# A change to a kernel

A Trainium2 kernel in Tile. Each change is traced through the code before it is run; then its result is given, and at the end why.

## The inputs

From the reference program:

~~~python
D_MODEL = 1024
BATCH = 1
SEQ = 1024
DEPTH = 1
DEC_BATCH = 8
DEC_SEQ = 8
PAST_LEN = 256
PAGE_SIZE = 128
RET_HEADS = 4
RET_DK = 128
RET_DV = 256
RET_QK = RET_HEADS * RET_DK
RET_V = RET_HEADS * RET_DV
RET_CHUNK = 128
ROPE_BASE = 10000.0
POOL_WINDOWS = (2, 4, 8, 16)
POOL_GROUPS = 4
POOL_GDIM = 128
POOL_WIDTH = POOL_GROUPS * POOL_GDIM
POOL_BUF = 15
NSA_HEADS = 8
NSA_KV_HEADS = 2
NSA_GROUP = NSA_HEADS // NSA_KV_HEADS
NSA_DH = 64
NSA_WIDTH = NSA_HEADS * NSA_DH
NSA_KV = NSA_KV_HEADS * NSA_DH
L_CMP = 32
L_SEL = 64
N_SEL = 16
WINDOW = 512
Q_BLOCK = 128
FORCE_SCORE = 1e4
N_BUCKETS = 32
MAX_DIST = 128
EPS = 1e-6
IN_SIZES = (RET_QK, RET_QK, RET_V, RET_V,
            POOL_WIDTH, POOL_WIDTH,
            NSA_WIDTH, NSA_KV, NSA_KV, NSA_KV, NSA_KV, NSA_KV, NSA_KV, 3 * NSA_HEADS, NSA_WIDTH,
            3 * D_MODEL)
D_IN = sum(IN_SIZES)
kernel_name = "hybrid_retention_pool_nsa_decoder_step"
~~~

The reference program's inputs, by name, type and shape:

~~~text
x_prompt: float32 [1, 1024, 1024]
x_sample: float32 [8, 8, 1024]
state_ret: float32 [1, 8, 4, 128, 256]
state_pool: float32 [1, 8, 15, 512]
cache_win: float32 [1, 8, 256, 2, 2, 64]
cache_cmp: float32 [1, 20, 128, 2, 2, 64]
cache_sel: float32 [1, 20, 128, 2, 2, 64]
page_table: int32 [8, 2]
norm_gain: float32 [1, 1024]
w_in: float32 [1, 1024, 8984]
w_pool: float32 [1, 4, 128, 128]
pool_scale: float32 [1, 512]
pe_cmp: float32 [1, 32, 2, 2, 64]
w_ck: float32 [1, 64, 64]
w_cv: float32 [1, 64, 64]
w_br_a: float32 [1, 1024, 1024]
w_br_b: float32 [1, 512, 1024]
w_br_c: float32 [1, 512, 1024]
w_out: float32 [1, 1024, 1024]
rel_bias: float32 [32, 8]
final_gain: float32 [1024]
~~~

## The kernel

This version passes the check below. Parts that the changes do not touch are left out, as marked.

~~~python
# ... lines 1 to 6 stand in the diff
import concourse.tile as tile
from concourse import mybir
F32 = mybir.dt.float32
F16 = mybir.dt.float16
BF16 = mybir.dt.bfloat16
I32 = mybir.dt.int32
AF = mybir.ActivationFunctionType
ALU = mybir.AluOpType
PSUM = bass.MemoryType.PSUM
DRAM = bass.MemoryType.DRAM
P = 128
NTOK = 1088
# ... lines 19 to 25 stand in the diff
NHL, NPT = 2, 2
A_S, A_TR, A_PJ, A_O = 4, 1, 2, 1
R_PJ, R_SA, R_SB = 3, 2, 3
N_DMA, K_DMA, Q_DMA = 3, 2, 1
POOL_ORDER = (3, 2, 1, 0)
TILES = (0, 1, 2, 3, 4, 5, 6, 8, 7)
NSTAGE = 5
# ... lines 33 to 38 left out
IWS = 1.0 / 64.0
# ... lines 40 to 43 left out
C_PU = 3072
C_PG = 3584
C_NQ = 4096
C_KV = 4608
C_NG = 5400
C_MG = 5912
# ... lines 50 to 54 left out
def shape_constants():
# ... lines 56 to 72 left out
    rope = np.zeros((NTOK, 2, P), np.float64)
# ... lines 74 to 95 left out
    pc = np.zeros((P, 4, 16), np.float64)
    for g, w in enumerate((2, 4, 8, 16)):
        pc[:, g, :] = 1.0 / np.minimum(np.arange(16) + 1, w)
    c["c_pcnt"] = pc.astype(f32)
    return c
class Kern:
    def __init__(self, ctx, tc, d, stage=99):
# ... lines 103 to 108 left out
        self.wq = tc.nc.sync
        self.wn, self.wp3 = {}, None
        self.post = None
    def nm(self, s):
        self.n += 1
        return f"{s}_{self.n}"
    def pool(self, es, name, bufs=1, space=None, side=None):
        kw = {"reuse_waits": "tile"}
        if space is not None:
            kw["space"] = space
        if side is not None:
            kw["side"] = side
        return es.enter_context(self.tc.tile_pool(name=name, bufs=bufs, **kw))
    def run(self):
        ctx = self.ctx
        right = ExitStack()
        self.setup(ctx)
        with ExitStack() as es:
            self.kvstore(es)
            with ExitStack() as e1:
# ... lines 129 to 135 stand in the diff
                self.pjb = A_PJ
                self.wq = self.nc.scalar
                self.eq = self.nc.scalar
                self.egd = self.dr.tile([N_EARLY, P, NTOK], F32, name="egd")
                deque(self.silu_c(sp, self.gc, C_NG, ps, self.wng), 0)
                fill = chain(self.silu_c(sp, self.ga[0], C_RG, ps), self.early_gates(sp, ps, range(N_FILL)))
                self.prompt_attention(sp, ps, fill)
                with self.tc.issue_after(self.after.ins):
                    deque(fill, 0)
                self.wq = self.eq = self.nc.sync
        self.wp3 = self.pool(right, "wpipe3", side="right")
        if GA2 < 8:
            self.ga.append(self.pool(right, "gate2", side="right").tile([P, 8 - GA2, 17, 2, 64], F16, name="ga2"))
        with ExitStack() as eo:
            self.smc = self.pool(eo, "smc")
# ... lines 151 to 157 stand in the diff
                pool = self.pooling(es, ps)
                next(pool)
# ... lines 160 to 166 stand in the diff
        n = self.wn[tag] = self.wn.get(tag, -1) + 1
        if self.wp3 and n % 3 == 2:
            return self.wp3.tile(shape, dtype, tag=tag, name=self.nm(tag), bufs=1)
        return self.wp.tile(shape, dtype, tag=tag, name=self.nm(tag), bufs=2)
    def wsplit(self, hi, lo, raw):
# ... lines 172 to 178 stand in the diff
        for src in srcs:
            n = src.shape[0]
# ... lines 181 to 188 stand in the diff
        nc = self.nc
        n = sum(x[1] for x in cols)
        hi, lo = out or [pool.tile([P, 8, n], F16, tag=tag + x, name=self.nm(tag + x), bufs=bufs) for x in "hl"]
        w = self.d["w_in"][0]
        for k in range(8):
            if between and k == 4:
                between()
            if 3 <= k < 3 + len(spare):
                raw = spare[k - 3]
            else:
                raw = self.wtile([P, 1024], F32, "raw")
            o = 0
            for c0, m in cols:
                nc.sync.dma_start(raw[:, o:o + m], w[k * P:(k + 1) * P, c0:c0 + m])
                o += m
            self.wsplit(hi[:, k, :], lo[:, k, :], raw[:, :n])
        return hi, lo
    def proj_t(self, out, hi, lo, t, c0, n):
        nc = self.nc
        m = self.tm(t)
        if t == 8:
            return self.cols2(out, self.xh[:, :, 1024:NTOK], self.xl[:, :, 1024:NTOK], hi, lo, c0, n)
        for k in range(8):
            xh = self.xh[:, k, t * P:t * P + m]
            xl = self.xl[:, k, t * P:t * P + m]
            nc.tensor.matmul(out, xh, hi[:, k, c0:c0 + n], start=(k == 0), stop=False)
            nc.tensor.matmul(out, xh, lo[:, k, c0:c0 + n], start=False, stop=False)
            nc.tensor.matmul(out, xl, hi[:, k, c0:c0 + n], start=False, stop=(k == 7))
    def cols2(self, out, xh, xl, hi, lo, c0, n):
        nc = self.nc
        n2 = n // 2
        for k in range(8):
            for a, b, c in ((xh, hi, 0), (xh, lo, 1), (xl, hi, 2)):
                for s in range(2):
                    cs = slice(c0 + s * n2, c0 + s * n2 + n2)
                    nc.tensor.matmul(out[s * 64:s * 64 + 64, :n2], a[:, k, :], b[:, k, cs],
                                     start=(k == 0 and c == 0), stop=(k == 7 and c == 2), tile_position=(0, s * 64))
    def proj_c(self, out, hi, lo, s0, n, ks=range(8)):
        nc = self.nc
        for k in ks:
            xh = self.xh[:, k, s0:s0 + n]
            xl = self.xl[:, k, s0:s0 + n]
            nc.tensor.matmul(out, hi[:, k, :], xh, start=(k == 0), stop=False)
            nc.tensor.matmul(out, hi[:, k, :], xl, start=False, stop=False)
            nc.tensor.matmul(out, lo[:, k, :], xh, start=False, stop=(k == 7))
    def evac(self, out, c0, ps, n, m):
        nc = self.nc
        if m == P:
            nc.scalar.activation(out[:, c0:c0 + n], ps[:, :n], AF.Copy, scale=IWS)
            return
        for s in range(2):
            nc.scalar.activation(out[:64, c0 + s * (n // 2):c0 + (s + 1) * (n // 2)], ps[s * 64:s * 64 + 64, :n // 2],
                                 AF.Copy, scale=IWS)
# ... lines 242 to 244 left out
    def setup(self, es):
        nc, d = self.nc, self.d
        self.cp = self.pool(es, "const")
        self.pp = self.pool(es, "persist")
        self.wp = self.pool(es, "wpipe")
        self.dr = self.pool(es, "scratch", space=DRAM)
        cp = self.cp
        self.ident = cp.tile([P, P], F32, name="ident")
        self.id16 = cp.tile([P, P], F16, name="id16")
# ... lines 254 to 261 stand in the diff
        x = xp.tile([P, 1024], F32, tag="x", name=self.nm("x"), bufs=2)
        src = d["x_sample"].rearrange("b t c -> (b t) c") if t == 8 else d["x_prompt"][0, t * P:(t + 1) * P, :]
        if t == 0:
            nc.sync.dma_start(x[:, :512], src[:, :512])
            nc.sync.dma_start(x[:, 512:], src[:, 512:])
            nc.sync.dma_start(gain, d["norm_gain"].broadcast_to([P, 1024]))
            nc.sync.dma_start(self.ident, d["c_ident"])
            nc.sync.dma_start(self.a4, d["c_a4"])
            nc.vector.tensor_copy(self.id16, self.ident)
        else:
            nc.sync.dma_start(x[:m], src)
        xs = xp.tile([P, 1024], F32, tag="xs", name=self.nm("xs"), bufs=2)
        ss = xp.tile([P, 2], F32, tag="ss", name=self.nm("ss"), bufs=2)
        cuts = (slice(0, 512), slice(512, 1024)) if t == 0 else (slice(0, 1024),)
        if t == 0:
            for i, c in enumerate(cuts):
                nc.scalar.activation(xs[:, c], x[:, c], AF.Square, accum_out=ss[:, i:i + 1])
            nc.vector.tensor_tensor(ss[:, 0:1], ss[:, 0:1], ss[:, 1:2], op=ALU.add)
# ... lines 280 to 284 left out
        if t >= N_DMA:
            xd = xp.tile([P, 2, 1024], F16, tag="xd", name=self.nm("xd"), bufs=1)
            nc.scalar.copy(xd[:m, 0], xs[:m])
            nc.gpsimd.tensor_tensor(xd[:m, 1], xs[:m], xd[:m, 0], op=ALU.subtract)
            for a, dst in enumerate((self.xh, self.xl)):
                nc.sync.dma_start_transpose(dst[:, :, t * P:t * P + m], xd[:m, a])
            return
        for q in range(2):
            tp = ps.tile([P, 4, P], F32, tag="tk", name=self.nm("tp"), bufs=2)
            for k in range(4):
                kk = q * 4 + k
                nc.tensor.transpose(tp[:, k, :m], xs[:m, kk * P:(kk + 1) * P], self.ident[:m, :m])
            hi = self.xh[:, q * 4:q * 4 + 4, t * P:t * P + m]
            lo = self.xl[:, q * 4:q * 4 + 4, t * P:t * P + m]
            nc.scalar.copy(hi, tp[:, :, :m])
            nc.vector.tensor_tensor(lo, tp[:, :, :m], hi, op=ALU.subtract)
    def rsqrt(self, out, ss, scale):
        nc = self.nc
        m = out.shape[0]
        nc.vector.tensor_scalar(out, ss, scale, 1e-6, op0=ALU.mult, op1=ALU.add)
        nc.gpsimd.tensor_tensor(out, out, self.half[:m], op=ALU.pow)
    def kvstore(self, es):
        self.ac = self.pool(es, "attc")
# ... lines 308 to 320 left out
        pp = self.pp
        self.kns = pp.tile([P, 4, 64], F16, name="kns")
        self.vns = pp.tile([P, 2, 2, 64], F16, name="vns")
        self.qsd = self.dr.tile([P, 2, 8, 64], F16, name="qsd")
        self.gates = pp.tile([P, 4, 3], F32, name="gates")
        self.pm = pp.tile([P, 2], F32, name="pm")
        self.wckd = pp.tile([P, 2, 64], F32, name="wckd")
        self.wcvd = pp.tile([P, 64], F32, name="wcvd")
        self.btab = self.dr.tile([8, NY], F32, name="btab")
    def bias_tables(self, bp, ps):
# ... lines 331 to 337 left out
        for s in range(4):
            oh.append(bp.tile([33, 512], F32, tag="oh", name=self.nm("oh"), bufs=4))
# ... lines 340 to 376 left out
    def phase_kv(self, es):
        nc, d = self.nc, self.d
        wk = self.pool(es, "kvw")
        kp = self.pool(es, "kvp", bufs=2)
        bp = self.pool(es, "bp", bufs=2, side="right")
        ps = self.pool(es, "kps", bufs=1, space=PSUM)
        gain = kp.tile([P, 1024], F32, name="gain", bufs=1)
        self.norm_tile(kp, ps, gain, 0)
        nq = [wk.tile([P, 8, 512], F16, name="nq" + x) for x in "hl"]
        spare = [x.rearrange("p k c -> p (k c)").bitcast(F32)[:, o:o + 1024] for x in nq for o in (0, 1024)]
        kh, kl = self.load_t(wk, [(C_KV, 792)], "kv", 1, spare=spare, between=lambda: self.norm_tile(kp, ps, gain, 1))
        cmt = kp.tile([P, 2, 32], F32, name="cmt", bufs=1)
        for n in range(NT + 1):
            if n == 0:
                qh, ql = self.load_t(wk, [(C_NQ, 512)], "nq", 1, out=nq)
# ... lines 392 to 395 left out
            if n < NT:
                self.kv_tile(kp, bp, ps, kh, kl, cmt, TILES[n])
# ... lines 398 to 403 left out
            if n == 7:
                self.wng = self.load_c(d["w_in"][0][:, C_NG:C_NG + P])
    def cmp_prompt(self, kp, ps, cmt):
# ... lines 407 to 410 left out
        for g in range(2):
            gr = slice(g * 64, g * 64 + 64)
            kc = ps.tile([P, 32], F32, tag="kc", name=self.nm("kc"), bufs=2)
            nc.tensor.matmul(kc, self.wckd[gr].rearrange("p a c -> p (a c)"), cmt[gr, 0, :], start=True, stop=True)
            nc.scalar.copy(self.kcst[:, g, 0, :], kc)
            nc.vector.tensor_tensor(self.kcst[:, g, 1, :], kc, self.kcst[:, g, 0, :], op=ALU.subtract)
            vc = ps.tile([P, 64], F32, tag="kc", name=self.nm("vc"), bufs=2)
            nc.tensor.matmul(vc, cmr[gr].rearrange("p a c -> p (a c)"), self.wcvd[gr], start=True, stop=True)
            for r in range(4):
                rr = slice(r * 32, r * 32 + 32)
                nc.scalar.copy(self.vbd[rr, g, 0, r, :], vc[rr])
                nc.vector.tensor_tensor(self.vbd[rr, g, 1, r, :], vc[rr], self.vbd[rr, g, 0, r, :], op=ALU.subtract)
    def kv_tile(self, kp, bp, ps, kh, kl, cmt, t):
# ... lines 424 to 426 left out
        pa = ps.tile([P, 512], F32, tag="pj", name=self.nm("pj"), bufs=3)
        self.proj_t(pa, kh, kl, t, 0, 512)
        self.evac(kvz, 0, pa, 512, m)
        pb = ps.tile([P, 512], F32, tag="pj", name=self.nm("pj"), bufs=3)
        self.proj_t(pb[:, :280], kh, kl, t, 512, 280)
        self.evac(kvz, 512, pb, 280, m)
        rows = slice(t * P, (t + 1) * P)
        if t < 8:
            dst = lambda n, r: od[n][0, 0, r].rearrange("s a g c -> s (a g c)")
# ... lines 436 to 439 left out
        else:
            dst = lambda n: od[n][0].rearrange("b s a g c -> (b s) (a g c)")
# ... lines 442 to 447 left out
        for br in range(2):
# ... lines 449 to 576 left out
    def head_probs(self, i, r, sc, sp):
        nc = self.nc
        s, nm, l = sc
        ns, nw, np_ = self.cuts(i)
        turned = [None, None]
        for br, c0, d0, c1 in ((1, ns, ns, ns + nw), (0, 0, np_, ns)):
            c0, d0, c1 = c0 * P, d0 * P, c1 * P
# ... lines 584 to 620 left out
    def cmp_attention(self, i, sp, ps):
# ... lines 622 to 631 left out
        st = sp.tile([P, 4, 8], F32, tag="st", name=self.nm("st"))
# ... lines 633 to 641 left out
        pc = sp.tile([P, 2, 2, P], F16, tag="pc", name=self.nm("pc"), bufs=1)
# ... lines 643 to 657 left out
    def head_scores(self, i, g, r, sp, ps):
# ... lines 659 to 667 left out
        s = sp.tile([P, 1664], F32, tag="S", name=self.nm("S"), bufs=3)
        st = sp.tile([P, 8], F32, tag="hst", name=self.nm("hst"), bufs=4)
        pn = ps.tile([P, 2, 256], F32, tag="s", name=self.nm("pn"), bufs=A_S)
        for br in range(2):
# ... lines 672 to 677 left out
        for br in range(2):
# ... lines 679 to 689 left out
        for c in range(nfs):
# ... lines 691 to 695 left out
            src, dst = (2, 4)[c], 0 if c == nfs - 1 else 4
            self.far(s[:, 512 * c:512 * c + n], pf[:, :n], cf, st[:, src:src + 1], st[:, dst:dst + 1])
        nm = sp.tile([P, 2], F32, tag="nm", name=self.nm("nm"), bufs=4)
# ... lines 699 to 721 left out
    def gated(self, dst, js, cs, src, pool, t=None):
# ... lines 723 to 740 left out
    def silu_c(self, sp, dst, c0, ps, first=None):
# ... lines 742 to 745 left out
        nxt = first or load(0)
        for j in range(nj):
            hi, lo = nxt
            if j < nj - 1:
                nxt = load(j + 1)
# ... lines 751 to 761 left out
    def sample_prep(self, rp, ps):
# ... lines 763 to 787 left out
        for b in range(2):
            pr = slice(b * 64, b * 64 + 64)
            for tt in range(4):
                c0 = (2 * tt + b) * 8
# ... lines 792 to 796 left out
        for c in range(18):
# ... lines 798 to 800 left out
            if c >= 2:
                raw = raws.pop(c - 2)
                cm = ps.tile([P, 2, 4], F32, tag="sa", name=self.nm("cms"), bufs=R_SA)
# ... lines 804 to 814 left out
            kc = ps.tile([P, 64], F32, tag="sa", name=self.nm("kc"), bufs=R_SA)
# ... lines 816 to 819 left out
            vc = ps.tile([64, 64], F32, tag="sa", name=self.nm("vc"), bufs=R_SA)
# ... lines 821 to 828 left out
    def sample_attention(self, sp, ps):
# ... lines 830 to 835 left out
        for tt in range(4):
            raws = []
            for b in range(2):
                bb = 2 * tt + b
                raw = sp.tile([P, 2, 2, 256], F32, tag="sraw", name=self.nm("sraw"), bufs=4)
# ... lines 841 to 845 left out
            ks = sp.tile([P, 2, 8, P], F16, tag="sks", name=self.nm("sks"))
# ... lines 847 to 854 left out
            s1 = ps.tile([P, 2, 256], F32, tag="sb", name=self.nm("s1"), bufs=2)
            s2 = ps.tile([P, 3, 64], F32, tag="sb", name=self.nm("s2"), bufs=2)
# ... lines 857 to 872 left out
            for br in range(2):
                nc.vector.tensor_tensor_reduce(out=s[:, br * 256:br * 256 + 256], in0=s1[:, br], in1=tcs, scale=1.0,
                                               scalar=LOW, op0=ALU.add, op1=ALU.max, accum_out=st[:, br:br + 1])
                nc.vector.tensor_tensor_reduce(out=s[:, 512 + br * 64:576 + br * 64], in0=s2[:, br], in1=tnw[:, tt],
                                               scale=1.0, scalar=st[:, br:br + 1], op0=ALU.add, op1=ALU.max,
# ... lines 878 to 892 left out
            ta = ps.tile([P, 4, P], F32, tag="st", name=self.nm("ta"), bufs=1)
            for c in range(4):
                nc.tensor.transpose(ta[:, c, :], s[:, c * P:(c + 1) * P], self.ident)
            tb = ps.tile([P, 2, P], F32, tag="st", name=self.nm("tb"), bufs=1)
# ... lines 897 to 921 left out
            to = ps.tile([P, 2, 8, 8], F32, tag="st", name=self.nm("sto"), bufs=1)
            nc.tensor.transpose(to.rearrange("p b h t -> p (b h t)"), oc.rearrange("p a c -> p (a c)"), self.ident)
            for b in range(2):
                c0 = (2 * tt + b) * 8
# ... lines 926 to 935 left out
        rp = self.pool(es, "rp", bufs=2)
# ... lines 937 to 981 left out
    def early_gates(self, sp, ps, units):
        nc = self.nc
        load = lambda e: self.load_c(self.d["w_in"][0][:, C_MG + e * P:C_MG + (e + 1) * P])
        nxt = load(units[0])
        for e in units:
            hi, lo = nxt
            if e < units[-1]:
                nxt = load(e + 1)
# ... lines 990 to 999 left out
    def ga_at(self, j):
        return (self.ga[0], j) if j < GA2 else (self.ga[1], j - GA2)
    def ret_tile(self, rp, ps, h, t, z, env):
# ... lines 1003 to 1009 left out
        cs = rope[:m, t, 0:1, :].to_broadcast([m, 2, P])
# ... lines 1011 to 1031 left out
        kh = rp.tile([P, P], F16, tag="kh", name=self.nm("kh"), bufs=3)
        kl = rp.tile([P, P], F16, tag="kl", name=self.nm("kl"), bufs=3)
        s0 = [self.ret_load(rp, h, c) for c in range(4)] if t == 8 else None
# ... lines 1035 to 1038 left out
        at = ps.tile([P, P], F32, tag="sa", name=self.nm("at"), bufs=R_SA)
# ... lines 1040 to 1066 left out
        st = rp.tile([P, 4], F32, tag="rst", name=self.nm("rst"), bufs=4)
# ... lines 1068 to 1070 left out
        nc.vector.tensor_scalar(st[:, 1:2], st[:, 0:1], c2[:, k, h:h + 1], 1e-6, op0=ALU.mult, op1=ALU.add)
        nc.gpsimd.tensor_tensor(st[:, 1:2], st[:, 1:2], self.half, op=ALU.pow)
        nc.gpsimd.tensor_tensor(st[:, 2:3], st[:, 1:2], rv[:, k, 0, h:h + 1], op=ALU.mult)
        yield
        oh = rp.tile([P, 4, P], F16, tag="oh", name=self.nm("oh"))
        of = oh.rearrange("p a c -> p (a c)")
        nc.scalar.activation(of[:, :256], ob, AF.Copy, scale=st[:, 2:3])
        nc.vector.scalar_tensor_tensor(of[:, 256:], ob, st[:, 2:3], of[:, :256], op0=ALU.mult, op1=ALU.subtract)
        ot = rp.tile([P, 4, P], F16, tag="ot", name=self.nm("ot"))
        nc.sync.dma_start_transpose(ot, of)
        yield
# ... lines 1082 to 1085 left out
    def ret_out(self, rp, ps, h, t, ot):
        nc = self.nc
        to = rp.tile([P, 2, P], F32, tag="to", name=self.nm("to"))
        nc.gpsimd.tensor_tensor(to, ot[:, 0:2], ot[:, 2:4], op=ALU.add)
        if t == 8:
            src = [self.padded(to[:, a]).rearrange("p j f t -> p f j t") for a in range(2)]
            out = rp.tile([P, 2, 64], F32, tag="to8", name=self.nm("to8"), bufs=1)
        else:
            src = out = to
        ga, j = self.ga_at(2 * h)
        self.gated(ga, slice(j, j + 2), slice(2 * t, 2 * t + self.tm(t) // 64), src, rp, out)
# ... lines 1097 to 1101 left out
    def ret_state(self, rp, ps, h, t, state, k, v, gd):
# ... lines 1103 to 1105 left out
        s = rp.tile([P, 256], F32, tag="S", name=self.nm("S"))
        if state is None:
            nc.vector.tensor_copy(s, pu)
        else:
            nc.vector.scalar_tensor_tensor(s, state[0], gd, pu, op0=ALU.mult, op1=ALU.add)
# ... lines 1111 to 1115 left out
        nc.scalar.copy(sh, s)
        nc.vector.tensor_tensor(sl, s, sh, op=ALU.subtract)
        return s, sh, sl
    def ret_load(self, rp, h, c):
        x = rp.tile([P, 2, 256], F32, tag="s0", name=self.nm("s0"), bufs=4)
        self.nc.sync.dma_start(x, self.d["state_ret"][0, 2 * c:2 * c + 2, h].rearrange("b k e -> k b e"))
        return x
    def ret_split(self, rp, x):
        xh = rp.tile([P, 2, 256], F16, tag="s0h", name=self.nm("s0h"))
        xl = rp.tile([P, 2, 256], F16, tag="s0l", name=self.nm("s0l"))
        self.nc.scalar.copy(xh, x)
        self.nc.vector.tensor_tensor(xl, x, xh, op=ALU.subtract)
        return xh, xl
    def ret_sample(self, rp, ps, h, o, qm, qh, ql, k, v, seq16, g8, states, split):
# ... lines 1130 to 1134 left out
        for f in range(2):
            r = slice(32 * f, 32 * f + 32)
            km = rp.tile([96, 4, P], F16, tag="km", name=self.nm("km"))
            vm = rp.tile([96, 256], F16, tag="vm", name=self.nm("vm"))
            for i, (a, b) in enumerate(((0, 0), (1, 0), (0, 1))):
                ri = slice(32 * i, 32 * i + 32)
                nc.vector.tensor_tensor(km[ri], k[a][r, None, :].to_broadcast([32, 4, P]),
                                        seq16[r, :, None].to_broadcast([32, 4, P]), op=ALU.mult)
                nc.scalar.copy(vm[ri], v[b][r])
            s0 = states[2 * f:2 * f + 2]
            pairs = split if f == 0 else [self.ret_split(rp, x) for x in s0]
            sh, sl = [[x[i][:, b] for x in pairs for b in range(2)] for i in range(2)]
            for i, (a, s) in enumerate(((0, sh), (0, sl), (1, sh))):
# ... lines 1148 to 1150 left out
            for c in range(2):
                b0 = 4 * f + 2 * c
                pu = ps.tile([P, 2, 256], F32, tag="sa", name=self.nm("su"), bufs=R_SA)
                for b in range(2):
                    nc.tensor.matmul(pu[:, b], km[:, 2 * c + b], vm, start=True, stop=True)
                nc.vector.scalar_tensor_tensor(s0[c], s0[c], g8, pu, op0=ALU.mult, op1=ALU.add)
                nc.gpsimd.dma_start(d["o_ret_s"][0, b0:b0 + 2, h].rearrange("b k e -> k b e"), s0[c])
    def pooling(self, es, ps):
        nc, d = self.nc, self.d
        bp = self.pool(es, "plc")
        wp = self.pool(es, "plw", bufs=2)
# ... lines 1162 to 1174 left out
        for q in range(5):
            if q < 4:
                dds[q] = self.pool_sums(POOL_ORDER[q], wp, ps, pcnt, sb, op, os_)
            if q == 0:
                yield
# ... lines 1180 to 1183 left out
    def pool_sums(self, g, wp, ps, pcnt, sb, op, os_):
        nc, d = self.nc, self.d
        w = 2 << g
        hi, lo = self.load_c(d["w_in"][0][:, C_PU + g * P:C_PU + g * P + P]) if g != POOL_ORDER[0] else self.wpu
# ... lines 1188 to 1190 left out
        for s0, n in KSEG:
            pj = ps.tile([P, 512], F32, tag="pj", name=self.nm("pj"), bufs=3)
            self.proj_c(pj[:, :n], hi, lo, s0, n)
            m = min(n, 1024 - s0)
            nc.scalar.activation(ue[:, 16 + s0:16 + s0 + m], pj[:, :m], AF.Copy, scale=IWS)
            if m < n:
                nc.scalar.activation(us[:, :, 15:23], pj[:, m:n].rearrange("p (b t) -> p b t", t=8), AF.Copy,
                                     scale=IWS)
# ... lines 1199 to 1211 left out
        while sh < w:
# ... lines 1213 to 1215 left out
            nc.vector.tensor_tensor(nx[:, a:], cur[:, a:], cur[:, a - sh:1040 - sh], op=ALU.add)
            nc.vector.tensor_tensor(nxs[:, :, a:], curs[:, :, a:], curs[:, :, a - sh:23 - sh], op=ALU.add)
            cur, curs, sh = nx, nxs, 2 * sh
        dd = wp.tile([P, NTOK], F32, tag="dd", name=self.nm("dd"), bufs=2)
        nc.vector.scalar_tensor_tensor(dd[:, 16:1024], cur[:, 32:1040], 1.0 / w, ue[:, 32:1040],
                                       op0=ALU.mult, op1=ALU.subtract)
        nc.vector.tensor_tensor(dd[:, 0:16], cur[:, 16:32], pcnt[:, g], op=ALU.mult)
        nc.vector.tensor_tensor(dd[:, 0:16], dd[:, 0:16], ue[:, 16:32], op=ALU.subtract)
        nc.vector.scalar_tensor_tensor(dd[:, 1024:].rearrange("p (b t) -> p b t", t=8), curs[:, :, 15:23], 1.0 / w,
                                       us[:, :, 15:23], op0=ALU.mult, op1=ALU.subtract)
        return dd
    def pool_gate(self, g, wp, ps, wpl, psc, dd):
        nc, d = self.nc, self.d
        hi, lo = self.load_c(d["w_in"][0][:, C_PG + g * P:C_PG + g * P + P])
        for s0, n in KSEG:
            pj = ps.tile([P, 512], F32, tag="pj", name=self.nm("pj"), bufs=3)
            self.proj_c(pj[:, :n], hi, lo, s0, n)
            th = wp.tile([P, 384], F32, tag="th", name=self.nm("th"), bufs=1)
            nc.scalar.activation(th[:, :n], pj[:, :n], AF.Tanh, scale=1.0 / 128)
            nc.vector.scalar_tensor_tensor(th[:, :n], th[:, :n], 1.0, pj[:, :n], op0=ALU.add, op1=ALU.mult)
            y = ps.tile([P, 384], F32, tag="pl", name=self.nm("y"), bufs=2)
            nc.tensor.matmul(y[:, :n], wpl[:, g], dd[:, s0:s0 + n], start=True, stop=True)
            nc.vector.scalar_tensor_tensor(th[:, :n], y[:, :n], psc[:, g:g + 1], th[:, :n],
                                           op0=ALU.mult, op1=ALU.mult)
            cs = slice(s0 // 64, (s0 + n) // 64)
# ... lines 1241 to 1308 stand in the diff
        nc.sync.dma_start(gain, bass.AP(tensor=fg.tensor, offset=fg.offset, ap=[[0, P], [1, 1024]]))
        xsamp = d["x_sample"].rearrange("b t c -> (b t) c")
        ysamp = d["o_y_s"].rearrange("b t c -> (b t) c")
        for t in (0, 1, 2, 3, 4, 5, 6, 8, 7):
            m = self.tm(t)
            rows = slice(t * P, t * P + P)
            x = yp.tile([P, 1024], F32, tag="x", name=self.nm("x2"))
            nc.sync.dma_start(x[:m], xsamp if t == 8 else d["x_prompt"][0, rows, :])
            y = yp.tile([P, 1024], F32, tag="y", name=self.nm("y"))
            st = yp.tile([P, 6], F32, tag="yst", name=self.nm("yst"))
# ... lines 1319 to 1325 stand in the diff
                    self.evac(y8, 0, py, n, m)
                    nc.vector.tensor_tensor(x[:m, cq], x[:m, cq], y8, op=ALU.add)
                else:
                    for k in range(8):
                        a, b = mh[:, k, rows], ml[:, k, rows]
                        nc.tensor.matmul(py[:, :n], a, woh[:, k, cq], start=(k == 0), stop=False)
                        nc.tensor.matmul(py[:, :n], a, wol[:, k, cq], start=False, stop=False)
                        nc.tensor.matmul(py[:, :n], b, woh[:, k, cq], start=False, stop=(k == 7))
                    nc.vector.scalar_tensor_tensor(x[:, cq], py[:, :n], IWS, x[:, cq], op0=ALU.mult, op1=ALU.add)
                nc.scalar.activation(y[:m, cq], x[:m, cq], AF.Square, accum_out=st[:m, q:q + 1])
                if q:
                    nc.vector.tensor_tensor(st[:m, 0:1], st[:m, 0:1], st[:m, q:q + 1], op=ALU.add)
            self.rsqrt(st[:m, 4:5], st[:m, 0:1], 1.0 / 1024)
            if t == 7:
                for c0, n in cuts[1:]:
                    nc.vector.tensor_tensor(x[:, c0:c0 + n], x[:, c0:c0 + n], gain[:, c0:c0 + n], op=ALU.mult)
            r = st[:m, 4:5]
            for q in range(2):
                cq = slice(q * 512, q * 512 + 512)
                if t == 7 and q:
                    nc.scalar.activation(y[:, cq], x[:, cq], AF.Copy, scale=r)
                else:
                    nc.vector.scalar_tensor_tensor(y[:m, cq], x[:m, cq], r, gain[:m, cq], op0=ALU.mult, op1=ALU.mult)
                dst = ysamp[:, cq] if t == 8 else d["o_y_p"][0, rows, cq]
                (nc.sync, nc.scalar)[q].dma_start(dst, y[:m, cq])
OUTS = [
# ... lines 1352 to 1354 left out
    ("o_win_p", (1, 1, 512, 2, 2, 64)), ("o_win_s", (1, 8, 264, 2, 2, 64)),
    ("o_cmp_p", (1, 1, 1024, 2, 2, 64)), ("o_cmp_s", (1, 8, 8, 2, 2, 64)),
    ("o_sel_p", (1, 1, 1024, 2, 2, 64)), ("o_sel_s", (1, 8, 8, 2, 2, 64)),
]
INS = ["x_prompt", "x_sample", "state_ret", "state_pool", "cache_win", "cache_cmp", "cache_sel", "page_table",
       "norm_gain", "w_in", "w_pool", "pool_scale", "pe_cmp", "w_ck", "w_cv", "w_br_a", "w_br_b", "w_br_c",
       "w_out", "rel_bias", "final_gain"]
# ... lines 1362 to 1368 stand in the diff
         for k, a in arrays.items()}
    for name, shape in OUTS:
        d[name] = nc.dram_tensor(name, shape, F32, kind="ExternalOutput").ap()
    with tile.TileContext(nc, schedule_with_timeline_sim=True) as tc:
        with ExitStack() as ctx:
            Kern(ctx, tc, d).run()
    r = run_bass_kernel_spmd(nc, [arrays], core_ids=[0])
    return tuple(np.asarray(r.results[0][name]) for name, _ in OUTS)
~~~

## The check

Each version is built for the chip and then run in the instruction-level simulator with its race detector on. The run must end, and the outputs must be finite and agree with the reference within bounds. A version can fail by a data race, a semaphore race, a deadlock, NaN or inf, wrong values, a read of memory that it has not written, or a refusal by the build. The simulator fills memory that was never written with NaN and refuses most reads of bytes that still belong to an earlier tile. Tile gives a tile its slot at its first write; tiles of one tag take their slots in the order in which the code first writes them, while other ready work may be reordered; a deadlock over slots is found when the kernel is built.

## Change 1, to the kernel above

~~~diff
--- before.py
+++ after.py
@@ -1,6 +1,6 @@
 import math
 from collections import deque
-from itertools import chain
+from itertools import chain, islice
 from contextlib import ExitStack
 import numpy as np
 import concourse.bass as bass
@@ -19,7 +19,8 @@
 NT = 9
 NKT = 8
 KSEG = ((0, 384), (384, 384), (768, 320))
-N_EARLY, N_FILL, GA2 = 9, 7, 4
+N_EARLY, N_FILL, GA2 = 8, 7, 4
+NBLK = 5
 FILL_A, FILL_B = 0.0, 3.6
 LAG = 2
 ND = (1, 2, 3, 4, 5, 6, 7, 8)
@@ -129,7 +130,8 @@
                 self.phase_kv(e1)
             rp = self.pool(right, "gate", side="right")
             self.ga = [rp.tile([P, GA2, 17, 2, 64], F16, name="ga")]
-            self.gc = rp.tile([P, 4, 17, 2, 64], F16, name="gc")
+            self.rp = rp
+            self.gc = rp.tile([P, 4, 17, 2, 64], F16, tag="gc", name="gc", bufs=1)
             with ExitStack() as e1:
                 sp = self.pool(e1, "attw", bufs=2)
                 ps = self.pool(e1, "aps", bufs=1, space=PSUM)
@@ -151,7 +153,8 @@
             self.pjb = R_PJ
             with ExitStack() as es:
                 self.retention(es, self.pool(es, "rps", bufs=1, space=PSUM))
-            self.gb = self.pool(right, "gbp", side="right").tile([P, 4, 17, 2, 64], F16, name="gb")
+            self.gbp = self.pool(right, "gbp", side="right")
+            self.gb = self.gbp.tile([P, 4, 17, 2, 64], F16, tag="gb", name="gb", bufs=1)
             with ExitStack() as es:
                 ps = self.pool(es, "sps", bufs=1, space=PSUM)
                 sp = self.pool(es, "smp", bufs=1)
@@ -160,7 +163,8 @@
                 self.sample_attention(sp, ps)
                 next(pool, None)
         with ExitStack() as es:
-            self.output(es, right)
+            self.output(es)
+        right.close()
         if self.post:
             self.post(self)
     def wtile(self, shape, dtype, tag):
@@ -172,7 +176,7 @@
         nc = self.nc
         nc.scalar.activation(hi, raw, AF.Copy, scale=WS)
         nc.vector.scalar_tensor_tensor(lo, raw, WS, hi, op0=ALU.mult, op1=ALU.subtract)
-    def load_c(self, *srcs):
+    def load_c(self, *srcs, out=None):
         nc = self.nc
         raw = self.wtile([P, 1024], F32, "raw")
         o = 0
@@ -181,8 +185,7 @@
             self.loaded = self.wq.dma_start(raw[:, o:o + n].rearrange("p (k c) -> p k c", c=P),
                                             src.rearrange("(k p) c -> p k c", p=P))
             o += n
-        hi = self.wtile([P, 8, P], F16, "whi")
-        lo = self.wtile([P, 8, P], F16, "wlo")
+        hi, lo = out or [self.wtile([P, 8, P], F16, x) for x in ("whi", "wlo")]
         self.wsplit(hi.rearrange("p k c -> p (k c)"), lo.rearrange("p k c -> p (k c)"), raw)
         return hi, lo
     def load_t(self, pool, cols, tag, bufs, out=None, spare=(), between=None):
@@ -254,8 +257,8 @@
         self.a4 = cp.tile([P, 4], F32, name="a4")
         self.half = cp.tile([P, 1], F32, name="half")
         nc.vector.memset(self.half, -0.5)
-        self.xh = self.pp.tile([P, 8, NTOK], F16, name="xh")
-        self.xl = self.pp.tile([P, 8, NTOK], F16, name="xl")
+        self.xh = self.pp.tile([P, 8, NTOK], F16, tag="xh", name="xh", bufs=1)
+        self.xl = self.pp.tile([P, 8, NTOK], F16, tag="xl", name="xl", bufs=1)
     def norm_tile(self, xp, ps, gain, t):
         nc, d = self.nc, self.d
         m = self.tm(t)
@@ -1241,68 +1244,168 @@
             tv = th[:, :n].rearrange("p (s c) -> p s c", c=64)
             nc.scalar.copy(self.gb[:, g, cs, 0, :], tv)
             nc.vector.tensor_tensor(self.gb[:, g, cs, 1, :], tv, self.gb[:, g, cs, 0, :], op=ALU.subtract)
-    def output(self, es, right):
+    def load_pair(self, wq, src, c0, c1):
+        nc = self.nc
+        kh = src.shape[0] // 256
+        n = kh * P
+        raw = []
+        for c in (c0, c1):
+            raw.append(self.wtile([P, 1024], F32, "raw"))
+            self.loaded = self.wq.dma_start(raw[-1][:, :2 * n].rearrange("p (k c) -> p k c", c=P),
+                                            src[:, c:c + P].rearrange("(k p) c -> p k c", p=P))
+        a11, a12, a21, a22 = [x[:, o:o + n] for x in raw for o in (0, n)]
+        s1, s2, s4 = [wq.tile([P, 512], F32, tag="ws", name=self.nm("ws"), bufs=3)[:, :n] for _ in range(3)]
+        nc.gpsimd.tensor_tensor(s1, a21, a22, op=ALU.add)
+        nc.gpsimd.tensor_tensor(s2, s1, a11, op=ALU.subtract)
+        nc.gpsimd.tensor_tensor(s4, a12, s2, op=ALU.subtract)
+        nc.gpsimd.tensor_tensor(a21, a11, a21, op=ALU.subtract)
+        for i, a in (("11", a11), ("12", a12), ("S2", s2), ("S1", s1), ("S3", a21), ("S4", s4), ("22", a22)):
+            t = self.wblock(wq)
+            self.wsplit(t[:, 0, :n], t[:, 1, :n], a)
+            yield i, t[:, :, :n].rearrange("p a (k c) -> p a k c", c=P)
+    def wblock(self, wq):
+        n = self.wn["blk"] = self.wn.get("blk", -1) + 1
+        i = n % (6 + NBLK)
+        if i < NBLK:
+            t = wq.tile([P, 8, P], F16, tag="blk", name=self.nm("blk"), bufs=NBLK)
+        else:
+            t = self.wtile([P, 8, P], F16, ("whi", "wlo")[i % 2])
+        return t.rearrange("p (a k) c -> p a (k c)", a=2)
+    def strassen(self, ps, A, B, tgt, done, between):
+        nc = self.nc
+        H, N = 544, 272
+        S = range(2)
+        def prod(a, b):
+            banks = []
+            kh = A[a].shape[2]
+            for s in S:
+                bank = ps.tile([P, 512], F32, tag="pg", name=self.nm("st"), bufs=8)[:, :N]
+                for k in range(kh):
+                    bh, bl = B(b, k, s * N, N)
+                    nc.tensor.matmul(bank, A[a][:, 0, k], bh, start=(k == 0), stop=False)
+                    nc.tensor.matmul(bank, A[a][:, 0, k], bl, start=False, stop=False)
+                    nc.tensor.matmul(bank, A[a][:, 1, k], bh, start=False, stop=(k == kh - 1))
+                banks.append(bank)
+            between()
+            return banks
+        c11, c12, c21, c22 = [[tgt[u][:, t * H + s * N:t * H + s * N + N] for s in S] for u in S for t in S]
+        def add(out, bank, x):
+            for s in S:
+                nc.vector.tensor_tensor(out[s], bank[s], x[s], op=ALU.add)
+        p = prod("11", "11")
+        for s in S:
+            nc.scalar.copy(c21[s], p[s])
+        add(c11, prod("12", "21"), c21)
+        done(0, 0, H)
+        add(c12, prod("S2", "T2"), c21)
+        add(c22, prod("S1", "T1"), c12)
+        p7 = prod("S3", "T3")
+        add(c21, p7, c12)
+        add(c12, prod("S4", "22"), c22)
+        done(0, H, H)
+        add(c22, p7, c22)
+        done(1, H, H)
+        add(c21, prod("22", "T4"), c21)
+        done(1, 0, H)
+    def right_sums(self, mp, hi, lo, new, kh=4):
+        nc = self.nc
+        H = 544
+        for k in range(kh):
+            f = mp.tile([P, 4, H], F32, tag="sg", name=self.nm("rs"), bufs=2)
+            bl = [(x[:, kk, t * H:t * H + H]) for kk, t in ((k, 0), (k, 1), (k + kh, 1), (k + kh, 0)) for x in (hi, lo)]
+            for i in range(4):
+                nc.gpsimd.tensor_tensor(f[:, i], bl[2 * i], bl[2 * i + 1], op=ALU.add)
+            for o, x, y in ((0, 1, 0), (1, 2, 1), (2, 2, 0), (3, 3, 2)):
+                nc.vector.tensor_tensor(f[:, o], f[:, x], f[:, y], op=ALU.subtract)
+            dst = [(bl[2], bl[3])] + [(x[:, 0, k], x[:, 1, k]) for x in new]
+            for i, (h, l) in enumerate(dst):
+                nc.scalar.copy(h, f[:, i])
+                nc.vector.tensor_tensor(l, f[:, i], h, op=ALU.subtract)
+        def factor(name, k, c0, n):
+            if name[0] == "T" and name != "T1":
+                x = new[{"3": 0, "2": 1, "4": 2}[name[1]]]
+                return x[:, 0, k, c0:c0 + n], x[:, 1, k, c0:c0 + n]
+            kk, t = {"11": (0, 0), "T1": (0, 1), "21": (kh, 0), "22": (kh, 1)}[name]
+            c = slice(t * H + c0, t * H + c0 + n)
+            return hi[:, kk + k, c], lo[:, kk + k, c]
+        return factor
+    def branch(self, ps, wb, src, ks, s0, n):
+        nc = self.nc
+        pb = ps.tile([P, 512], F32, tag="pg", name=self.nm("pb"), bufs=8)
+        cs = slice(s0 // 64, (s0 + n) // 64)
+        for q, k in enumerate(ks):
+            a, e = src(q)
+            bh, bl = a[:, e, cs, 0, :], a[:, e, cs, 1, :]
+            nc.tensor.matmul(pb[:, :n], wb[0][:, k], bh, start=(q == 0), stop=False)
+            nc.tensor.matmul(pb[:, :n], wb[0][:, k], bl, start=False, stop=False)
+            nc.tensor.matmul(pb[:, :n], wb[1][:, k], bh, start=False, stop=(q == len(ks) - 1))
+        return pb[:, :n]
+    def output(self, es):
         nc, d = self.nc, self.d
         mp = self.pool(es, "mrg")
         ps = self.pool(es, "ops", bufs=1, space=PSUM)
-        mh = mp.tile([P, 8, NTOK], F16, name="mh")
-        ml = mp.tile([P, 8, NTOK], F16, name="ml")
-        woh = mp.tile([P, 8, 1024], F16, name="woh")
-        wol = mp.tile([P, 8, 1024], F16, name="wol")
+        acc = mp.tile([P, 8, NTOK], F32, name="acc")
         w = d["w_in"][0]
+        pairs = [(j, j + 4) for j in range(4)]
         with ExitStack() as e:
             wk = self.pool(e, "mwk", bufs=2)
+            tx = [wk.tile([P, 2, 4, 544], F16, name=f"tx{i}", bufs=1) for i in range(3)]
+            rx = self.right_sums(wk, self.xh, self.xl, tx)
+            gates = [(br, p) for br in (1, 2) for p in pairs]
+            load_g = lambda br, p: self.load_pair(wk, w, *[C_MG + br * 1024 + j * P for j in p])
+            for p in pairs:
+                wb = self.load_c(*[d["w_br_b"][0][:, j * P:j * P + P] for j in p])
+                if p == pairs[-1]:
+                    nxt = dict(load_g(*gates[0]))
+                for i, j in enumerate(p):
+                    for s0, n in KSEG:
+                        pb = self.branch(ps, wb, lambda q: (self.gb, q), range(4 * i, 4 * i + 4), s0, n)
+                        nc.scalar.copy(acc[:, j, s0:s0 + n], pb)
+            for gi, (br, p) in enumerate(gates):
+                wg, nxt = nxt, {}
+                if br == 2:
+                    wb = self.load_c(*[d["w_br_c"][0][:, j * P:j * P + P] for j in p],
+                                     out=[self.wblock(wk).rearrange("p a (k c) -> p (a k) c", c=P) for _ in range(2)])
+                more = load_g(*gates[gi + 1]) if gi < len(gates) - 1 else iter(())
+                nxt.update(islice(more, NBLK - 1 if br == 1 else NBLK - 3))
+                if gi == 1:
+                    with self.tc.issue_after(self.loaded.ins):
+                        nc.sync.dma_start(d["o_win_s"][0, :, 0:256].rearrange("b s a g c -> b (s a g c)"),
+                                          d["cache_win"][0].rearrange("b s a g c -> b (s a g c)"))
+                sg = wk.tile([P, 2, NTOK], F32, tag="sg", name=self.nm("sg"))
+                def done(u, c0, n):
+                    o = sg[:, u, c0:c0 + n]
+                    nc.scalar.activation(o, o, AF.Tanh, scale=1.0 / 128)
+                    if br == 1:
+                        a = acc[:, p[u], c0:c0 + n]
+                        nc.vector.scalar_tensor_tensor(a, o, 1.0, a, op0=ALU.add, op1=ALU.mult)
+                self.strassen(ps, wg, rx, [sg[:, 0], sg[:, 1]], done, lambda: nxt.update(islice(more, 1)))
+                nxt.update(more)
+                if br == 2:
+                    for i, j in enumerate(p):
+                        for s0, n in KSEG:
+                            pb = self.branch(ps, wb, lambda q: (self.gc, q), range(4 * i, 4 * i + 4), s0, n)
+                            o = sg[:, i, s0:s0 + n]
+                            nc.vector.scalar_tensor_tensor(o, o, 1.0, pb, op0=ALU.add, op1=ALU.mult)
+                            nc.gpsimd.tensor_tensor(acc[:, j, s0:s0 + n], acc[:, j, s0:s0 + n], o, op=ALU.add)
+            mh, ml = [x.tile([P, 8, NTOK], F16, tag=t, name=self.nm("m"), bufs=1)
+                      for x, t in ((self.gbp, "gb"), (self.rp, "gc"))]
+            wo = [self.pp.tile([P, 8, NTOK], F16, tag=x, name=self.nm(x), bufs=1)[:, :, :1024] for x in ("xh", "xl")]
             for j in range(8):
-                cj = slice(j * P, (j + 1) * P)
-                acc = [wk.tile([P, 384], F32, tag=f"acc{s}", name=self.nm("acc"), bufs=1) for s in range(3)]
-                wb = None
-                for br in range(3):
-                    early = br * 8 + j < N_EARLY
-                    if not early:
-                        gh, gl = self.load_c(w[:, C_MG + br * 1024 + j * P:C_MG + br * 1024 + (j + 1) * P])
-                    if br == 0:
-                        wb = self.load_c(d["w_br_a"][0][:, cj])
-                        if j == 1:
-                            with self.tc.issue_after(self.loaded.ins):
-                                nc.sync.dma_start(d["o_win_s"][0, :, 0:256].rearrange("b s a g c -> b (s a g c)"),
-                                                  d["cache_win"][0].rearrange("b s a g c -> b (s a g c)"))
-                        src, ks = self.ga_at, range(0, 8)
-                    elif br == 1:
-                        wb = self.load_c(d["w_br_b"][0][:, cj], d["w_br_c"][0][:, cj])
-                        src, ks = lambda q: (self.gb, q), range(0, 4)
-                    else:
-                        src, ks = lambda q: (self.gc, q), range(4, 8)
-                    for si, (s0, n) in enumerate(KSEG):
-                        sg = wk.tile([P, 384], F32, tag="sg", name=self.nm("sg"))
-                        if early:
-                            nc.sync.dma_start(sg[:, :n], self.egd[br * 8 + j, :, s0:s0 + n])
-                        else:
-                            pg = ps.tile([P, 512], F32, tag="pg", name=self.nm("pg"), bufs=4)
-                            self.proj_c(pg[:, :n], gh, gl, s0, n)
-                            nc.scalar.activation(sg[:, :n], pg[:, :n], AF.Tanh, scale=1.0 / 128)
-                        pb = ps.tile([P, 512], F32, tag="pb", name=self.nm("pb"), bufs=4)
-                        cs = slice(s0 // 64, (s0 + n) // 64)
-                        for q, k in enumerate(ks):
-                            a, e = src(q)
-                            bh, bl = a[:, e, cs, 0, :], a[:, e, cs, 1, :]
-                            nc.tensor.matmul(pb[:, :n], wb[0][:, k], bh, start=(q == 0), stop=False)
-                            nc.tensor.matmul(pb[:, :n], wb[0][:, k], bl, start=False, stop=False)
-                            nc.tensor.matmul(pb[:, :n], wb[1][:, k], bh, start=False, stop=(q == len(ks) - 1))
-                        dst = acc[si] if br == 0 else sg
-                        nc.vector.scalar_tensor_tensor(dst[:, :n], sg[:, :n], 1.0, pb[:, :n],
-                                                       op0=ALU.add, op1=ALU.mult)
-                        if br:
-                            nc.vector.tensor_tensor(acc[si][:, :n], acc[si][:, :n], sg[:, :n], op=ALU.add)
-                        if br == 2:
-                            nc.scalar.activation(mh[:, j, s0:s0 + n], acc[si][:, :n], AF.Copy, scale=1.0 / 128)
-                            nc.vector.scalar_tensor_tensor(ml[:, j, s0:s0 + n], acc[si][:, :n], 1.0 / 128,
-                                                           mh[:, j, s0:s0 + n], op0=ALU.mult, op1=ALU.subtract)
-        right.close()
-        self.wp3 = None
-        for k in range(8):
-            raw = self.wtile([P, 1024], F32, "raw")
-            nc.sync.dma_start(raw, d["w_out"][0][k * P:(k + 1) * P, :])
-            self.wsplit(woh[:, k], wol[:, k], raw)
+                wb = self.load_c(d["w_br_a"][0][:, j * P:j * P + P])
+                raw = self.wtile([P, 1024], F32, "raw")
+                nc.sync.dma_start(raw, d["w_out"][0][j * P:(j + 1) * P, :])
+                self.wsplit(wo[0][:, j], wo[1][:, j], raw)
+                for s0, n in KSEG:
+                    sg = wk.tile([P, 2, NTOK], F32, tag="sg", name=self.nm("sa"))[:, 0, :n]
+                    nc.sync.dma_start(sg, self.egd[j, :, s0:s0 + n])
+                    pb = self.branch(ps, wb, self.ga_at, range(8), s0, n)
+                    nc.vector.scalar_tensor_tensor(sg, sg, 1.0, pb, op0=ALU.add, op1=ALU.mult)
+                    nc.gpsimd.tensor_tensor(sg, sg, acc[:, j, s0:s0 + n], op=ALU.add)
+                    nc.scalar.activation(mh[:, j, s0:s0 + n], sg, AF.Copy, scale=1.0 / 128)
+                    nc.vector.scalar_tensor_tensor(ml[:, j, s0:s0 + n], sg, 1.0 / 128, mh[:, j, s0:s0 + n],
+                                                   op0=ALU.mult, op1=ALU.subtract)
+        woh, wol = wo
         yp = self.pool(es, "yp", bufs=2)
         gain = yp.tile([P, 1024], F32, name="fgain", bufs=1)
         fg = d["final_gain"]
@@ -1319,7 +1422,7 @@
             cuts = ((0, 512), (512, 320), (832, 192)) if t == 7 else ((0, 512), (512, 512))
             for q, (c0, n) in enumerate(cuts):
                 cq = slice(c0, c0 + n)
-                py = ps.tile([P, 512], F32, tag="pg", name=self.nm("py"), bufs=4)
+                py = ps.tile([P, 512], F32, tag="pg", name=self.nm("py"), bufs=8)
                 if t == 8:
                     self.cols2(py, mh[:, :, 1024:], ml[:, :, 1024:], woh, wol, c0, n)
                     y8 = yp.tile([64, 512], F32, tag="y8", name=self.nm("y8"), bufs=1)
@@ -1362,7 +1465,7 @@
 def kernel(**inputs):
     import concourse.bacc as bacc
     from concourse.bass_utils import run_bass_kernel_spmd
-    nc = bacc.Bacc("TRN2", target_bir_lowering=False, num_devices=1)
+    nc = bacc.Bacc("TRN2", target_bir_lowering=False, num_devices=1, dynamic_dma_scratch_size=2048)
     arrays = {name: np.ascontiguousarray(inputs[name]) for name in INS}
     arrays.update(shape_constants())
     d = {k: nc.dram_tensor(k, a.shape, mybir.dt.from_np(a.dtype), kind="ExternalInput").ap()
~~~

### Trace

1. The diff, in order.
- `islice` is imported, `N_EARLY` goes from 9 to 8, and `NBLK = 5` is new.
- `gc`, `gb`, `xh` and `xl` get explicit tags with `bufs=1`. Their pools are kept as `self.rp`, `self.gbp` and `self.pp`.
- `right.close()` moves behind `output`.
- `load_c` gains `out=`.
- New functions are `load_pair` (tags raw, ws), `wblock` (blk, whi, wlo), `strassen` (tag pg, 8 banks), `right_sums` (tag sg, overwrites part of xh/xl) and `branch`.
- `output` is rewritten with `acc`, `tx0..2` and `sg`. `mh`/`ml` take the slots of gb/gc, and `wo` those of xh/xl.
- `py` uses `bufs=8`. The DMA scratch becomes 2048.

2. Do the seven products give the four quadrants? `right_sums` first sets f0=B11, f1=B12, f2=B22, f3=B21. The four subtractions then give f0=B12-B11 (T1), f1=B22-B12 (T3), f2=B22-T1 (T2) and f3=B21-T2 (T4, sign reversed against Winograd). `dst` puts them in B12's place, tx0, tx1 and tx2. `factor` maps T3 to 0, T2 to 1, T4 to 2 and T1 to (0, 1), which matches. On the weight side, S1=a21+a22, S2=S1-a11, S4=a12-S2, and S3=a11-a21 in place, after S1 has read a21.

3. The target chain: c21=P1, c11=P2+P1, c12=P1+P6, c22=c12+P5, c21=c12+P7, c12=c22+P3, c22=c22+P7, c21=c21+A22(B21-T2). These are the Winograd results, the last sign included. Does a `done` tanh spoil a value still needed? c11 is not read after `done(0, 0, H)`. c12 is read for c21 before it is replaced. c22 is read for c12 before its own end. Nothing is spoiled.

4. Raw B12 is destroyed by `right_sums`. Does anything need it later? `factor` has no name for it, and the gates of branch 0 are in `egd`. The projections that read xh stand earlier in the program and are tracked accesses. T1 for each k is written after all four sums of that k are in `f`. Token ranges are 2·544=1088, and 272 fp32 per matmul fit one 2 KiB bank.

5. PSUM: each `prod` takes two of eight one-bank slots. `p7` stays open over `prod("S4", "22")` only, so at most four banks are needed. Each accumulation group of a `prod` has its own bank and a `start`, so the clearing rule of the Trainium skill's "PSUM — Partial Sum Buffer" cannot hit a neighbour. `ops` has only the tag pg: eight banks exactly.

6. Slots of `wblock`: period 11, with indices 0–4 on blk, 5, 7, 9 on wlo and 6, 8, 10 on whi, three slots each with wp3. Block m therefore reuses block m-11. Can a load wait for a product that needs that load?
- Gate 0 has blocks 0–6. At gi=0 four more are written, 7–10. After the first product block 11 takes block 0's slot, then 12 takes 1 and 13 takes 2.
- At gi=1, 14–17 replace 3–6, all consumed; 18 replaces 7 after its product.
- At gi=4 gate 4 is 28–34. The branch weights take 35, 36 (over 24, 25), then 37, 38 (over 26, 27), then 39–43 over 28–32, each after its product.
- At gi=5, 44, 45 replace 33, 34, and 46, 47 replace 35, 36, whose `branch` reads ended gi=4.
- At gi=6, 53, 54 replace 42, 43, and 55, 56 replace 44, 45. At gi=7, `iter(())` adds none.
Product order 11, 12, S2, S1, S3, S4, 22 equals load order, so no cycle forms.

7. The start of that ring: `load_c` of the last pair holds one whi and one wlo. Block 9 is the third wlo after it, written at gi=0, when the last pair's branches are already in the program. Raw needs two for a pair, plus one for `load_c`, of three slots; ws needs three of three, and a new generator starts only after the former is drained. No slot wait points forward.

8. Reused persistent slots: gb is 4·17·2·64=8704 elements and mh is 8·1088=8704. gb's last reads are in the first pair loop, gc's in the br=2 branches, and xh's in the last strassen. All precede the first writes of mh, ml and wo. Could mh land on ga? The tag is "gc", while ga is named apart. The `nq` tiles of the passing code, both live in a one-buffer pool with only `name`, show that names separate tags, so tx0..2 are three slots.

9. Scaling: acc holds branch b times its weight scale. br=1 computes (tanh+1)·acc, and br=2 adds (tanh+1)·pb to it. The final loop adds branch a with `egd[j]`, j=0..7, then multiplies by 1/128 as before. `wb` of two 512-row sources is indexed by k=4i+q with gate element q, so column block j=p[i] meets its weights. `done` covers both u and both halves before sg is read. Is `egd[7]` written? `N_FILL` gives 0–6; the later call is left out, so no line contradicts its use of `N_EARLY`.

10. Engines: the new gpsimd operands (raw, ws, xh, xl, f, sg, acc) are all SBUF. PSUM is read by ScalarE or VectorE, one PSUM input each. The window copy still runs once, at gi=1, on the sync queue behind `self.loaded`, whose `self.wq` is sync again. In the last loop `wo` needs its raw after `load_c`, two of three slots.

11. Space during `output`, bytes per partition: xh+xl 34816; wpipe 16384; wp3 8192; ga, ga2, gc, gb 69632; acc 34816; tx 26112; sg 17408; ws 6144; blk 10240. The sum is 223744. Small persist tiles, padded: kns 512, vns 512, wckd 512, wcvd 256, gates 64, pm 32 = 1888. Const: 512+256+32+32 = 832. The total is 226464. The limit is a little under 224·1024-2048 = 227328, so about 700 bytes remain. `smc` is closed before, and yp (about 22.6 KB) opens after mwk closes.

12. The smaller scratch: the Trainium skill's "Debugging Trainium Hangs" warns of too many descriptors for the carveout on the Pool queue. The printed Pool DMA in `ret_sample` moves 128·2 runs of 1 KiB, some 17 descriptors on each of 16 engines. 2048 bytes hold 128 descriptors of 16 bytes per partition of ring, so this one fits. The cache gathers are left out.

13. Closing order: gbp, gate2, wp3 and gate close after `output`'s own stack, and wp3 is still open for each `wtile`. mh and ml are read until the last y tile, before `right.close()`.

14. Weighing: numerically, the split operands keep about 22 bits, and Winograd sums grow values by a small factor, which the bounds of an fp32-like kernel should bear. The riskiest new access is the refill of a weight block inside `strassen`. It is closed by `between()` standing after the product that frees the block, 11 places back. What remains is the thin margin of about 700 bytes and the scratch size, neither of which the printed lines turn into a failure. The forecast is that the version passes.

Verdict before the run: it passes the check (chance of passing: 83 in 100).

### Result

The version passed the check. It also gave the right result on a Trainium2 chip.

## Why change 1 passed

A near version deadlocked:

~~~text
DeadlockException: Deadlock detected!
Tile tx_13092 (needed by I-13107, InstTensorCopy from kernel.py::1330) is waiting for a slot of tag 'tx' (without tag= or offset=, a tile's tag is its name) of pool 'mwk' (bufs=1); all of that tag's slots are held by tx_13091.
Tile rs_2235_13128 (needed by I-13129, InstTensorTensor from kernel.py::1325) is waiting for a slot of tag 'sg' of pool 'mwk' (bufs=2); all of that tag's slots are held by rs_2233_13094, rs_2234_13111.
Tile raw_2324_14019 (needed by I-14020, InstDMACopy from kernel.py::1255) is waiting for a slot of tag 'raw' of pool 'wpipe3' (bufs=1); all of that tag's slots are held by raw_2304_13787.
[cut]
~~~

From that version to this one (the hunks that bear on the fault; 8 others are left out):

~~~diff
--- before.py
+++ after.py
@@ -1358,5 +1350,5 @@
         with ExitStack() as e:
             wk = self.pool(e, "mwk", bufs=2)
-            tx = [wk.tile([P, 2, 4, 544], F16, name="tx", bufs=1) for _ in range(3)]
+            tx = [wk.tile([P, 2, 4, 544], F16, name=f"tx{i}", bufs=1) for i in range(3)]
             rx = self.right_sums(wk, self.xh, self.xl, tx)
             gates = [(br, p) for br in (1, 2) for p in pairs]
@@ -1472,5 +1466,5 @@
     import concourse.bacc as bacc
     from concourse.bass_utils import run_bass_kernel_spmd
-    nc = bacc.Bacc("TRN2", target_bir_lowering=False, num_devices=1, dynamic_dma_scratch_size=4096)
+    nc = bacc.Bacc("TRN2", target_bir_lowering=False, num_devices=1, dynamic_dma_scratch_size=2048)
     arrays = {name: np.ascontiguousarray(inputs[name]) for name in INS}
     arrays.update(shape_constants())
~~~

The easiest place to break was the three right-hand sums. `right_sums` writes `new[0]`, `new[1]` and `new[2]` for k=0, and `factor` reads all three until the last `strassen`. They must therefore be live together, which `name=f"tx{i}", bufs=1` allows: three names, three tags, one slot each.

The near version had `name="tx", bufs=1` for all three. The message states the rule: without `tag=` or `offset=`, "a tile's tag is its name". tx_13092 then waited for a slot held by tx_13091, which could not be released, since its `strassen` reads also need the other sums.

The `sg` line follows. rs_2233 and rs_2234 hold both slots, likely the k=0 and k=1 sums, whose copies into the missing tiles never ran. The wait on `raw` is likely a later effect, as the message does not link it.

Separate slots cost 2·8704 = 17408 bytes more. By the trace's sum the total is 226464 bytes. With `dynamic_dma_scratch_size=4096` the limit would be a little under 225280 and the kernel about 1,300 bytes over; with 2048 it fits by about 700. No run of the separate slots with 4096 is shown.

Whether any of the 8 hunks left out would also have caused a lock is not shown.

The trace in hindsight. Step 8 decided it: separate names mean separate tags, so `tx0` to `tx2` are three slots, as the message confirms. Step 14 ranked the block refill as the riskiest access, yet the near run failed first on `tx`.

Step 8 is false in this: "Could mh land on ga? The tag is "gc"". `mh` takes tag `gb` of `self.gbp`; `ml` takes `gc`.

The recounts of steps 6 and 11 hold: the ring has 11 slots, each refill stands 11 places back, and the bytes are 226464 against a little under 227328.

Step 9 on `egd[7]`, step 11's completeness and step 12 on the cache gathers rested on left-out lines. The pass and the chip run settle that these inputs work.

To carry over. When a change creates several tiles in a comprehension that are read together, check that each has its own name or tag, or enough `bufs`, and then add the bytes of the separate slots against the limit.
